# A change to a kernel

A Trainium2 kernel in Tile for eight cores. Each change is traced through the code before it is run; then its result is given, and at the end why.

## The inputs

From the reference program:

~~~python
D_MODEL = 2048
BATCH = 1
SEQ = 256
DEPTH = 1
HEAD_DIM = 128
DIFF_HEADS = D_MODEL // 512
DIFF_V_DIM = 2 * HEAD_DIM
FOX_HEADS = D_MODEL // 256
Q_BLOCK = 128
ROPE_THETA = 10000.0
N_GROUPS = 4
EXPERTS_PER_GROUP = 8
N_EXPERTS = N_GROUPS * EXPERTS_PER_GROUP
TOP_K = 2
EXPERT_FF = D_MODEL // 4
MOE_BLOCK = 128
LN_EPS = 1e-5
DEEPNORM_ALPHA = (2 * DEPTH) ** 0.25
DEEPNORM_BETA = (8 * DEPTH) ** -0.25
DIFF_QK_COLS = DIFF_HEADS * 2 * HEAD_DIM
DIFF_V_COLS = DIFF_HEADS * DIFF_V_DIM
FOX_QK_COLS = FOX_HEADS * HEAD_DIM
FOX_V_COLS = FOX_HEADS * HEAD_DIM
GATE_COLS = 2 * D_MODEL
IN_SIZES = (DIFF_QK_COLS, DIFF_QK_COLS, DIFF_V_COLS, FOX_QK_COLS, FOX_QK_COLS, FOX_V_COLS, FOX_HEADS, GATE_COLS)
IN_COLS = sum(IN_SIZES)
IN_SPLITS = tuple(np.cumsum(IN_SIZES)[:-1].tolist())
VALUE_SEGMENTS = (2, 5)
kernel_name = "hybrid_diffattn_fox_hmoe_deepnorm"
~~~

The reference program's inputs, by name, type and shape, before any split over the cores:

~~~text
x: bfloat16 [1, 256, 2048]
w_in: bfloat16 [1, 2048, 10248]
b_forget: bfloat16 [1, 8]
lam_q1: bfloat16 [1, 128]
lam_k1: bfloat16 [1, 128]
lam_q2: bfloat16 [1, 128]
lam_k2: bfloat16 [1, 128]
diff_norm_g: bfloat16 [1, 4, 256]
w_proj_diff: bfloat16 [1, 1024, 2048]
w_proj_fox: bfloat16 [1, 1024, 2048]
w_out: bfloat16 [1, 2048, 2048]
ln1_g: bfloat16 [1, 2048]
ln1_b: bfloat16 [1, 2048]
w_router_group: bfloat16 [1, 2048, 4]
b_router_group: bfloat16 [1, 4]
w_router_expert: bfloat16 [1, 4, 2048, 8]
b_router_expert: bfloat16 [1, 4, 8]
w_gate: bfloat16 [1, 32, 2048, 512]
w_up: bfloat16 [1, 32, 2048, 512]
w_down: bfloat16 [1, 32, 512, 2048]
ln2_g: bfloat16 [1, 2048]
ln2_b: bfloat16 [1, 2048]
~~~

## The kernel

This version passes the check below.

~~~python
import math
import numpy as np
import ml_dtypes
from concourse import mybir, bass
from concourse.libnrt import PhysicalAddress
from concourse.replica_groups import get_dma_mask_from_physical
BF = mybir.dt.bfloat16
F32 = mybir.dt.float32
FP = mybir.dt.float16
U32 = mybir.dt.uint32
AX = ("core_a", "core_b", "hbm")
AF = mybir.ActivationFunctionType
OP = mybir.AluOpType
XL = mybir.AxisListType
ALL = [list(range(8))]
ALPHA = 2.0 ** 0.25
LAM_INIT = 0.8 - 0.6 * math.exp(0.0)
EPS = 1e-5
SCALE = 128 ** -0.5
CAP = 64
def input_shard_spec():
    return {
        "w_gate": (None, AX, None, None),
        "w_up": (None, AX, None, None),
        "w_down": (None, AX, None, None),
        "w_proj_diff": (None, None, AX),
        "w_proj_fox": (None, None, AX),
        "w_out": (None, AX, None),
    }
def _tables():
    bf = ml_dtypes.bfloat16
    inv = 10000.0 ** (-np.arange(0, 128, 2, dtype=np.float32) / 128.0)
    ang = np.arange(256, dtype=np.float32)[:, None] * inv[None, :]
    cos = np.concatenate([np.cos(ang), np.cos(ang)], 1).T
    sin = np.concatenate([np.sin(ang), np.sin(ang)], 1).T
    rope = np.zeros((2, 128, 2, 256), np.float32)
    rope[0, :, 0], rope[0, :, 1] = cos, sin
    rope[1, :, 0], rope[1, :, 1] = 1.0, 0.0
    i = np.arange(128)
    ident = np.eye(128, dtype=np.float32)
    rot = np.zeros((128, 128), np.float32)
    for m in range(64):
        rot[m + 64, m] = -1.0
        rot[m, m + 64] = 1.0
    strict = (i[:, None] < i[None, :]).astype(np.float32)
    z = np.zeros((128, 240), np.float32)
    for r in range(8):
        for p in range(16):
            z[r * 16 + p, 112 + p] = 1.0
    s16 = np.zeros((128, 4, 128), np.float32)
    for k in range(4):
        for r in range(128):
            s16[k * 4 + (r // 16) % 4, k, r] = 1.0
    same = ((i[:, None] // 64 == i[None, :] // 64) & (i[:, None] % 16 == i[None, :] % 16)) * 0.25
    iota = np.broadcast_to(np.arange(1, 65, dtype=np.float32)[None], (128, 64))
    iota8 = np.broadcast_to(np.arange(8, dtype=np.float32)[None], (128, 8))
    ch = np.concatenate([ident, rot, strict, same, z, iota, iota8], 1).astype(np.float16)
    s16 = s16[0:16].reshape(16, 512).astype(bf)
    return rope, ch, s16
def kernel(tc, ins, outs):
    nc = tc.nc
    V, S, G, PE, SP = nc.vector, nc.scalar, nc.gpsimd, nc.tensor, nc.sync
    rope_np, ch_np, s16_np = _tables()
    rope_d = nc.inline_tensor(rope_np, name="rope_tab")
    ch_d = nc.inline_tensor(ch_np, name="ch_tab")
    s16_d = nc.inline_tensor(s16_np, name="s16_tab")
    md_np = np.zeros((2, 128, 4), np.float32)
    md_np[0, :, 0] = 1.0
    md_np[1, :, 1] = 1.0
    md_d = nc.inline_tensor(md_np, name="md_tab")
    from contextlib import ExitStack
    es2 = ExitStack()
    with ExitStack() as es:
        es.enter_context(tc.manual_schedule(engines={
            mybir.EngineType.PE, mybir.EngineType.DVE, mybir.EngineType.Activation, mybir.EngineType.SP, mybir.EngineType.Pool}))
        cst = es.enter_context(tc.sbuf_pool(name="cst", bufs=1))
        wp = es.enter_context(tc.sbuf_pool(name="wp", bufs=1))
        big = es.enter_context(tc.sbuf_pool(name="big", bufs=1))
        ps = es.enter_context(tc.psum_pool(name="ps", bufs=8))
        NW = 16
        S_preload = nc.scalar.preload_act_table_set
        DEPTH = 4
        issued = []
        smalls = []
        def spdma(out, in_, throttle=True):
            d = SP.dma_start(out=out, in_=in_)
            if throttle:
                if len(issued) >= DEPTH:
                    tc.add_manual_dep(d.ins, issued[-DEPTH].ins.name,
                                      mybir.DependencyInfo(mybir.DependencyClass.Sync, mybir.DependencyReason.DATA),
                                      reason="bounded prefetch queue")
                issued.append(d)
                if smalls:
                    o, i_ = smalls.pop(0)
                    SP.dma_start(out=o, in_=i_)
            return d
        def W(shape, name, dt=BF):
            return wp.tile(shape, dt, name=name, tag="w", bufs=NW)
        def C(shape, dt, name):
            return cst.tile(shape, dt, name=name)
        def T(shape, dt, name):
            return cst.tile(shape, dt, name=name, tag="t2k", bufs=8)
        def P(shape, dt=F32, name="pb"):
            t = ps.tile([128, 512], F32, name=name, tag="b", bufs=8)
            ap = t[:] if dt == F32 else t[:].bitcast(dt)
            return ap
        x = ins["x"][0]
        w_in = ins["w_in"][0].rearrange("(j p) c -> p j c", p=128)
        nc.scalar.preload_act_table_set("natural_log_exp_and_others")
        ch = C([128, 512 + 312], FP, "ch")
        S.dma_start(out=ch[:], in_=ch_d[:])
        identh, rotm, strict, same_h = (ch[:, k * 128:(k + 1) * 128] for k in range(4))
        selz = ch[:, 512:752]
        identb = C([128, 128], BF, "identb")
        V.tensor_copy(identb[:], identh)
        ident = identb[:]
        x_sb = W([128, 2, 2048], "x_sb")
        for hh in range(2):
            for b in range(2):
                spdma(x_sb[:, b, hh * 1024:(hh + 1) * 1024], x[b * 128:(b + 1) * 128, hh * 1024:(hh + 1) * 1024])
        pid = SP.partition_id()
        pida = S.partition_id()
        wf = C([128, 16, 2], BF, "wf")
        S.dma_start(out=wf[:], in_=w_in[:, :, bass.ds((pida % 4) * 2 + 6144, 2)])
        rope = big.tile([128, 2, 256], F32, name="rope", tag="C", bufs=1)
        S.dma_start(out=rope[:], in_=rope_d[bass.ds(pida // 4, 1)].rearrange("o p a t -> p (o a) t"))
        s16t = C([16, 512], BF, "s16t")
        S.dma_start(out=s16t[:], in_=s16_d[:])
        s16 = s16t[:].rearrange("p (k r) -> p k r", k=4)
        def Cap(shape, dt, name):
            return C(shape, dt, name)[:]
        mask, ones_b, ones_h = Cap([128, 128], BF, "mask"), Cap([128, 128], BF, "ones_b"), Cap([128, 128], FP, "ones_h")
        tri2, same4, nsame4 = Cap([128, 256], F32, "tri2"), Cap([128, 128], F32, "same4"), Cap([128, 128], F32, "nsame4")
        ident_f, epsc = Cap([128, 128], F32, "ident_f"), Cap([128, 4], F32, "epsc")
        iota_f = Cap([128, 72], F32, "iota_f")
        ones_f, iota1, iota8 = tri2[:, 128:256], iota_f[:, 0:64], iota_f[:, 64:72]
        def derive_tables():
            V.memset(ones_b, 1.0)
            V.memset(ones_h, 1.0)
            V.memset(tri2[:, 128:256], 1.0)
            V.memset(epsc, 0.0)
            V.memset(epsc[:, 1:2], EPS)
            V.tensor_scalar(mask, strict, -1e30, None, OP.mult)
            V.tensor_tensor(tri2[:, 0:128], strict, identh, OP.add)
            V.tensor_copy(same4, same_h)
            V.tensor_scalar(nsame4, same_h, -1.0, None, OP.mult)
            V.tensor_copy(ident_f, identh)
            V.tensor_copy(iota_f, ch[:, 752:824])
        base = pid * 256 + (pid // 4) * 2048
        wsec = {}
        def wload(nm, off, bb):
            t = W([128, 16, 256], "w" + nm)
            for hh in range(4):
                spdma(t[:, hh * 4:(hh + 1) * 4, :], w_in[:, hh * 4:(hh + 1) * 4, bass.ds(bb + off, 256)])
            wsec[nm] = t
        md = C([128, 4], F32, "md")
        bfg = C([128, 2], BF, "bfg")
        lamv = T([1, 4, 128], BF, "lamv")
        dng = C([128, 2], BF, "dng")
        xown = C([128, 512], BF, "xown")
        lnp = C([16, 512], BF, "lnp")
        wrr = C([128, 16, 4], BF, "wrr")
        wre = C([128, 4, 16, 8], BF, "wre")
        br = C([1, 40], BF, "br")
        V.memset(br[:, 4:8], -3e38)
        sm_ = smalls.append
        sm_((md[:], md_d[bass.ds(pid // 4, 1)].rearrange("o p a -> p (o a)")))
        sm_((bfg[:], ins["b_forget"][:, bass.ds((pid % 4) * 2, 2)].to_broadcast([128, 2])))
        for k, nm in enumerate(("lam_q1", "lam_k1", "lam_q2", "lam_k2")):
            sm_((lamv[:, k, :], ins[nm][:, :]))
        sm_((dng[:], ins["diff_norm_g"][0][bass.ds(pid % 4, 1)].rearrange("o (e p) -> p (o e)", p=128)))
        sm_((wrr[:], ins["w_router_group"][0].rearrange("(p j) g -> p j g", j=16)))
        for g in range(4):
            sm_((wre[:, g], ins["w_router_expert"][0, g].rearrange("(p j) e -> p j e", j=16)))
        for k, nm in enumerate(("ln1_g", "ln1_b", "ln2_g", "ln2_b")):
            sm_((lnp[k * 4:(k + 1) * 4, :], ins[nm].rearrange("o (q f) -> (o q) f", q=4)))
        for b in range(2):
            sm_((xown[b * 64:(b + 1) * 64, :], x[bass.ds(pid * 16 + b * 128, 16), :].rearrange("p (q f) -> q p f", q=4)))
        sm_((br[:, 0:4], ins["b_router_group"][:, :]))
        sm_((br[:, 8:40], ins["b_router_expert"][:, :, :].rearrange("o g e -> o (g e)")))
        gbase = pid * 256
        wload("k", 1024, base)
        wload("q", 0, base)
        wload("v", 2048, base)
        wload("g0", 6152, gbase)
        wload("g1", 8200, gbase)
        wg2 = [wsec["g0"], wsec["g1"]]
        wpj = W([128, 2, 8, 256], "wpj")
        for k, nm in enumerate(("w_proj_diff", "w_proj_fox")):
            for hh in range(2):
                spdma(wpj[:, k, hh * 4:hh * 4 + 4], ins[nm][0].rearrange("(j p) c -> p j c", p=128)[:, hh * 4:hh * 4 + 4, :])
        wout = W([128, 2, 2048], "wout")
        for hh in range(2):
            for k in range(2):
                spdma(wout[:, k, hh * 1024:(hh + 1) * 1024],
                      ins["w_out"][0, k * 128:(k + 1) * 128, hh * 1024:(hh + 1) * 1024])
        xT = W([128, 16, 256], "xT")
        for jj in range(4):
            tp = P(None, BF, "tp").rearrange("p (j t) -> p j t", j=4)
            for j4 in range(4):
                for b in range(2):
                    j = jj * 4 + j4
                    PE.transpose(tp[:, j4, b * 128:(b + 1) * 128], x_sb[:, b, j * 128:(j + 1) * 128], ident)
            (V.tensor_copy if jj % 2 == 0 else S.copy)(xT[:, jj * 4:(jj + 1) * 4, :], tp)
        derive_tables()
        qk = {}
        pqs = {}
        def proj_qk(nm):
            pq = P(None, F32, "pq").rearrange("p (h t) -> p h t", h=2)
            for h in range(2):
                for j in range(16):
                    PE.matmul(pq[:, h, :], wsec[nm][:, j, h * 128:(h + 1) * 128], xT[:, j, :],
                              start=j == 0, stop=j == 15)
            raw = T([128, 2, 256], FP, "raw" + nm)
            S.copy(raw[:], pq)
            t1 = T([128, 2, 256], F32, "t1" + nm)
            V.tensor_tensor(t1[:], pq, rope[:, 0:1, :].to_broadcast([128, 2, 256]), OP.mult)
            pqs[nm] = (raw, t1)
        def rope_qk(nm):
            raw, t1 = pqs[nm]
            pr = P(None, F32, "pr").rearrange("p (h t) -> p h t", h=2)
            PE.matmul(pr, rotm, raw[:], start=True, stop=True)
            t2 = T([128, 2, 256], F32, "t2" + nm)
            V.tensor_tensor(t2[:], pr, rope[:, 1:2, :].to_broadcast([128, 2, 256]), OP.mult)
            r = C([128, 2, 256], FP, "r" + nm)
            V.tensor_tensor(r[:], t1[:], t2[:], OP.add)
            qk[nm] = r
        proj_qk("k")
        pf = P(None, F32, "pf")
        for b in range(2):
            for j in range(16):
                PE.matmul(pf[:, b * 2:b * 2 + 2], xT[:, j, b * 128:(b + 1) * 128], wf[:, j, :],
                          start=j == 0, stop=j == 15)
        rope_qk("k")
        z = C([128, 4], F32, "zf")
        V.tensor_tensor(z[:].rearrange("p (b h) -> p b h", b=2), pf[:, 0:4].rearrange("p (b h) -> p b h", b=2),
                        bfg[:].unsqueeze(1).to_broadcast([128, 2, 2]), OP.add)
        za = C([128, 4], F32, "za")
        S.activation(za[:], z[:], AF.Abs)
        S.activation(za[:], za[:], AF.Exp, scale=-1.0)
        S.activation(za[:], za[:], AF.Ln, bias=1.0)
        nl = C([128, 4], F32, "nl")
        V.scalar_tensor_tensor(nl[:], z[:], 0.0, za[:], OP.min, OP.subtract)
        V.tensor_scalar(nl[:], nl[:], -1.0 / SCALE, md[:, 1:2], OP.mult, OP.mult)
        nlb = T([128, 4, 128], F32, "nlb")
        V.tensor_copy(nlb[:], nl[:].unsqueeze(2).to_broadcast([128, 4, 128]))
        proj_qk("q")
        lp = T([1, 2, 128], F32, "lp")
        ls = C([1, 8], F32, "ls")
        V.tensor_tensor(lp[:, 0, :], lamv[:, 0, :], lamv[:, 1, :], OP.mult)
        V.tensor_tensor(lp[:, 1, :], lamv[:, 2, :], lamv[:, 3, :], OP.mult)
        V.tensor_reduce(ls[:, 0:2], lp[:], XL.X, OP.add)
        S.activation(ls[:, 2:4], ls[:, 0:2], AF.Exp)
        V.tensor_tensor(ls[:, 4:5], ls[:, 3:4], ls[:, 2:3], OP.subtract)
        V.tensor_scalar(ls[:, 4:5], ls[:, 4:5], -LAM_INIT, None, OP.add)
        pv = P(None, F32, "pv").rearrange("p (b e) -> p b e", b=2)
        v_sb = C([128, 2, 256], FP, "v_sb")
        for b in range(2):
            for j in range(16):
                PE.matmul(pv[:, b, :], xT[:, j, b * 128:(b + 1) * 128], wsec["v"][:, j, :],
                          start=j == 0, stop=j == 15)
            if b == 0:
                rope_qk("q")
        plm = P(None, F32, "plm")
        PE.matmul(plm[:, 0:1], ones_f[0:1, :], ls[:, 4:5], start=True, stop=True)
        sc = C([128, 8], F32, "sc")
        V.tensor_copy(sc[:, 0:1], plm[:, 0:1])
        V.tensor_tensor(sc[:, 1:2], sc[:, 0:1], md[:, 0:1], OP.mult)
        V.tensor_tensor(sc[:, 2:3], sc[:, 1:2], md[:, 1:2], OP.add)
        gm = C([128, 2], F32, "gm")
        V.tensor_scalar(gm[:], dng[:], 1.0 - LAM_INIT, md[:, 0:1], OP.mult, OP.mult)
        V.tensor_scalar(gm[:], gm[:], md[:, 1:2], None, OP.add)
        mdh = C([128, 1], F32, "mdh")
        V.tensor_scalar(mdh[:], md[:, 0:1], -0.5, None, OP.mult)
        S.copy(v_sb[:], pv)
        pgs = {}
        def gate(k, c):
            if c == 0:
                pgs[k] = P(None, F32, "pg").rearrange("p (c t) -> p c t", c=2)
            for j in range(16):
                PE.matmul(pgs[k][:, c, :], wg2[k][:, j, c * 128:(c + 1) * 128], xT[:, j, :], start=j == 0, stop=j == 15)
        AT = [C([128, 2, 256], FP, f"AT{m}") for m in range(2)]
        sps = {}
        for i in range(2):
            n = 128 * (i + 1)
            for h in range(2):
                sp_ = P(None, F32, "sp")
                PE.matmul(sp_[:, 0:n], qk["q"][:, h, i * 128:(i + 1) * 128], qk["k"][:, h, 0:n], start=True, stop=False)
                PE.matmul(sp_[:, 0:n], nlb[:, h, :], tri2[:, 0:n], start=False, stop=False)
                if i == 1:
                    PE.matmul(sp_[:, 128:256], nlb[:, 2 + h, :], tri2[:, 0:128], start=False, stop=False)
                PE.matmul(sp_[:, n - 128:n], ident, mask, start=False, stop=True)
                sps[i, h] = sp_
        gate(0, 0)
        aa, prob, rs = {}, {}, {}
        mxs = {}
        for i in range(2):
            n = 128 * (i + 1)
            for h in range(2):
                sp_ = sps[i, h]
                mx = C([128, 2], F32, f"mx{i}{h}")
                mxs[i, h] = mx
                V.tensor_reduce(mx[:, 0:1], sp_[:, 0:n], XL.X, OP.max)
                V.tensor_scalar(mx[:, 0:1], mx[:, 0:1], -SCALE, None, OP.mult)
                pr_ = big.tile([128, n], F32, name=f"prob{i}{h}", tag="Y", bufs=4)
                S.activation(pr_[:], sp_[:, 0:n], AF.Exp, bias=mx[:, 0:1], scale=SCALE, accum_out=mx[:, 1:2])
                prob[i, h] = pr_
        for i in range(2):
            n = 128 * (i + 1)
            for h in range(2):
                ri = C([128, 1], F32, f"ri{i}{h}")
                V.reciprocal(ri[:], mxs[i, h][:, 1:2])
                rs[i, h] = ri
            cc_ = C([128, 3], F32, f"cc{i}")
            V.tensor_tensor(cc_[:, 0:1], rs[i, 1][:], sc[:, 1:2], OP.mult)
            V.tensor_tensor(cc_[:, 1:2], rs[i, 1][:], sc[:, 2:3], OP.mult)
            V.tensor_tensor(cc_[:, 2:3], rs[i, 0][:], md[:, 0:1], OP.mult)
            for m in range(2):
                tmp = T([128, n], F32, f"tmp{i}{m}")
                S.mul(tmp[:], prob[i, 1][:], cc_[:, m:m + 1])
                a = T([128, n], FP, f"a{i}{m}")
                V.scalar_tensor_tensor(a[:], prob[i, 0][:], rs[i, 0][:] if m == 0 else cc_[:, 2:3], tmp[:], OP.mult, OP.add)
                aa[i, m] = a
        gate(0, 1)
        for i in range(2):
            n = 128 * (i + 1)
            for m in range(2):
                tpa = P(None, FP, "tpa")
                for kt in range(i + 1):
                    PE.transpose(tpa[:, kt * 128:(kt + 1) * 128], aa[i, m][:, kt * 128:(kt + 1) * 128], identh)
                (S.copy if m == 0 else V.tensor_copy)(AT[m][:, 0:i + 1, i * 128:(i + 1) * 128],
                                                      tpa[:, 0:n].rearrange("p (k q) -> p k q", q=128))
        po = P(None, F32, "po").rearrange("p (e q) -> p e q", e=2)
        for m in range(2):
            PE.matmul(po[:, m, :], v_sb[:, 0, m * 128:(m + 1) * 128], AT[m][:, 0, :], start=True, stop=False)
            PE.matmul(po[:, m, 128:256], v_sb[:, 1, m * 128:(m + 1) * 128], AT[m][:, 1, 128:256], start=False, stop=True)
        sq = T([128, 2, 256], BF, "sq")
        S.activation(sq[:], po, AF.Square)
        wrc = T([128, 16, 40], BF, "wrc")
        V.memset(wrc[:, :, 4:8], 0.0)
        V.tensor_copy(wrc[:, :, 0:4], wrr[:])
        V.tensor_copy(wrc[:, :, 8:40].rearrange("p j (g e) -> p j g e", g=4), wre[:].rearrange("p g j e -> p j g e"))
        pws = []
        for hh in range(2):
            pw = P(None, BF, "pw").rearrange("p (j r) -> p j r", j=8)
            for j in range(8):
                PE.transpose(pw[0:40, j, :], wrc[:, hh * 8 + j, :], ident)
            pws.append(pw)
        pss = P(None, F32, "pss")
        for m in range(2):
            PE.matmul(pss[:, 0:256], ones_b, sq[:, m, :], start=m == 0, stop=m == 1)
        rr = T([128, 256], F32, "rr")
        epst = C([128, 1], F32, "epst")
        V.memset(epst[:], EPS)
        S.activation(rr[:], pss[:, 0:256], AF.Ln, bias=epst[:], scale=1.0 / 256)
        S.activation(rr[:], rr[:], AF.Exp, scale=mdh[:])
        gate(1, 0)
        gate(1, 1)
        oT = C([128, 2, 256], FP, "oT")
        for m in range(2):
            V.scalar_tensor_tensor(oT[:, m, :], po[:, m, :], gm[:, m:m + 1], rr[:], OP.mult, OP.mult)
        oA = big.tile([128, 8, 512], FP, name="oA", tag="A", bufs=1)
        rcv = big.tile([128, 2, 2048], FP, name="rcv", tag="C", bufs=1)
        cc1 = es2.enter_context(tc.collective(replica_groups=ALL, shared_outs=[oA[:], rcv[:]], sems=3))
        inc1 = cc1.remote_dma_broadcast_einops(oA[:], oT[:].rearrange("p e t -> p (e t)"), remote_sem=cc1.sems[0], repeat="R p f -> S p R f")
        cc1.wait_inc(cc1.sems[0], inc1, acquire=[oA[:]])
        wrT = W([40, 128, 16], "wrT")
        S_preload("silu_and_others")
        sg = [T([128, 2, 256], F32, f"sg{k}") for k in range(2)]
        S.activation(sg[0][:], pgs[0], AF.Tanh, scale=0.5)
        S.activation(sg[1][:], pgs[1], AF.Tanh, scale=0.5)
        S_preload("exp_and_others")
        for hh in range(2):
            V.tensor_copy(wrT[:, :, hh * 8:(hh + 1) * 8], pws[hh][0:40].rearrange("p j r -> p r j"))
        pw2 = P(None, BF, "pw2")[:, 0:640].rearrange("p (j c) -> p j c", j=16)
        wrTf = wrT[:].rearrange("c p j -> c (p j)")
        gb = C([128, 4, 512], BF, "gb")
        pgb = [P(None, F32, "pgb") for k in range(2)]
        for k in range(2):
            PE.matmul(pgb[k], s16[:, k, :], lnp[:], start=True, stop=True)
        for j in range(16):
            PE.transpose(pw2[:, j, :], wrTf[:, j * 128:(j + 1) * 128], ident[0:40, 0:40])
        for k in range(2):
            V.tensor_scalar(sg[k][:], sg[k][:], 0.5, 0.5, OP.mult, OP.add)
        S.copy(gb[:, 0, :], pgb[0])
        S.copy(gb[:, 1, :], pgb[1])
        wr = C([128, 16, 40], BF, "wr")
        V.tensor_copy(wr[:], pw2)
        pgb = [P(None, F32, "pgb") for k in range(2)]
        for k in range(2):
            PE.matmul(pgb[k], s16[:, 2 + k, :], lnp[:], start=True, stop=True)
            S.copy(gb[:, 2 + k, :], pgb[k])
        def pe_fill(n):
            pd = P(None, F32, "pd")
            for k in range(n):
                PE.matmul(pd, ident, xT[:, 0:2, :].rearrange("p a b -> p (a b)"), start=True, stop=True)
        mT = T([128, 2, 256], FP, "mT")
        pus = [P(None, F32, "pu").rearrange("p (c t) -> p c t", c=2) for k in range(2)]
        for c in range(2):
            for k in range(2):
                for j in range(8):
                    r, e = k * 4 + j // 2, j % 2
                    PE.matmul(pus[k][:, c, :], wpj[:, k, j, c * 128:(c + 1) * 128], oA[:, r, e * 256:(e + 1) * 256],
                              start=j == 0, stop=j == 7)
                V.tensor_tensor(sg[k][:, c], sg[k][:, c], pus[k][:, c], OP.mult)
            V.tensor_tensor(mT[:, c], sg[0][:, c], sg[1][:, c], OP.add)
        pin = big.tile([128, 2, 2048], FP, name="pin", tag="B", bufs=1)
        incs = []
        for b in range(2):
            pms = [P(None, F32, "pm") for n in range(4)]
            for k in range(2):
                for n in range(4):
                    PE.matmul(pms[n], mT[:, k, b * 128:(b + 1) * 128], wout[:, k, n * 512:(n + 1) * 512],
                              start=k == 0, stop=k == 1)
            for n in range(4):
                (V.tensor_copy if n % 2 == 0 else S.copy)(pin[:, b, n * 512:(n + 1) * 512], pms[n])
            incs.append(cc1.remote_dma_broadcast_einops(rcv[:, b], pin[:, b], remote_sem=cc1.sems[1 + b],
                                                        rearrange="R (S p) f -> S (R p) f"))
        xa = T([128, 512], F32, "xa")
        V.tensor_scalar(xa[:], xown[:], ALPHA, None, OP.mult)
        py1 = P(None, F32, "py1")
        PE.matmul(py1, ident_f, xa[:], start=True, stop=False)
        pe_fill(8)
        for b in range(2):
            cc1.wait_inc(cc1.sems[1 + b], incs[b], acquire=[rcv[:, b]])
        es2.close()
        nhalf = C([128, 1], F32, "nhalf")
        V.memset(nhalf[:], -0.5)
        def reduce_k(py, k, rows, stop):
            PE.matmul(py, selz[:, 112 - 16 * k:240 - 16 * k], rows, start=False, stop=stop)
        def stat_ps():
            pst = P(None, F32, "pst")
            PE.matmul(pst[:, 0:3], same4, epsc[:, 0:3], start=True, stop=False)
            return pst
        def layer_norm(py, pst, kg, name, dst):
            st = C([128, 6], F32, "st" + name)
            V.bn_stats(st[:], py)
            mv = C([128, 2], F32, "mv" + name)
            V.bn_aggr(mv[:], st[:])
            PE.matmul(pst[:, 2:3], nsame4, mv[:, 0:1], start=False, stop=False)
            V.scalar_tensor_tensor(mv[:, 1:2], mv[:, 0:1], mv[:, 0:1], mv[:, 1:2], OP.mult, OP.add)
            PE.matmul(pst[:, 0:2], same4, mv[:], start=False, stop=True)
            m2 = C([128, 4], F32, "m2" + name)
            V.tensor_copy(m2[:, 0:3], pst[:, 0:3])
            V.scalar_tensor_tensor(m2[:, 3:4], m2[:, 0:1], m2[:, 2:3], m2[:, 1:2], OP.mult, OP.add)
            rstd = C([128, 1], F32, "rstd" + name)
            G.tensor_tensor(rstd[:], m2[:, 3:4], nhalf[:], OP.pow)
            t = T([128, 512], F32, "lnt" + name)
            V.scalar_tensor_tensor(t[:], py, m2[:, 0:1], gb[:, kg, :], OP.subtract, OP.mult)
            V.scalar_tensor_tensor(dst, t[:], rstd[:], gb[:, kg + 1, :], OP.mult, OP.add)
            return t, rstd
        pst1 = stat_ps()
        for k in range(8):
            reduce_k(py1, k, rcv[:, k // 4, (k % 4) * 512:(k % 4 + 1) * 512], k == 7)
        hb = C([128, 512], FP, "hb")
        t1_, rstd1 = layer_norm(py1, pst1, 0, "1", hb[:])
        hA = big.tile([128, 4096], FP, name="hA", tag="A", bufs=1)
        wc = C([128, 2, 4], F32, "wc")
        cc2 = es2.enter_context(tc.collective(replica_groups=ALL, shared_outs=[hA[:], wc[:]], sems=2))
        inc3 = cc2.remote_dma_broadcast_einops(hA[:], hb[:], remote_sem=cc2.sems[0], repeat="R (k p) f -> S (R p) (k f)", sizes={"k": 8})
        ph = P(None, FP, "ph")
        for f in range(4):
            PE.transpose(ph[:, f * 128:(f + 1) * 128], hb[:, f * 128:(f + 1) * 128], identh)
        hTq = T([128, 4, 4, 32], FP, "hTq")
        phv = ph[:, 0:512].rearrange("p (f b q t) -> p f b q t", f=4, b=2, q=4)
        S.copy(hTq[:, :, :, 16:32], phv[:, :, 1])
        V.tensor_copy(hTq[:, :, :, 0:16], phv[:, :, 0])
        pl = P(None, F32, "pl")
        PE.matmul(pl[0:32, 0:40], ones_b[0:1, 0:32], br[:], start=True, stop=False)
        for f in range(4):
            for q in range(4):
                PE.matmul(pl[0:32, 0:40], hTq[:, f, q, :], wr[:, q * 4 + f, :], start=False, stop=q + f == 6)
        mg = C([32, 8], F32, "mg")
        V.max(mg[:], pl[0:32, 0:8])
        ig = C([32, 8], U32, "ig")
        V.max_index(ig[:], mg[:], pl[0:32, 0:8])
        igf = C([32, 2], F32, "igf")
        V.tensor_copy(igf[:, 0:1], ig[:, 0:1])
        V.tensor_scalar(igf[:, 1:2], mg[:, 0:1], -1.0, None, OP.mult)
        ge = C([32, 5], F32, "ge")
        S.activation(ge[:, 0:4], pl[0:32, 0:4], AF.Exp, bias=igf[:, 1:2], accum_out=ge[:, 4:5])
        oh = C([32, 4], F32, "oh")
        V.tensor_scalar(oh[:], iota8[0:32, 0:4], igf[:, 0:1], None, OP.is_equal)
        sm = T([32, 4, 8], F32, "sm")
        V.tensor_tensor(sm[:], pl[0:32, 8:40].rearrange("p (g e) -> p g e", g=4), oh[:].unsqueeze(2).to_broadcast([32, 4, 8]), OP.mult)
        sel = C([32, 8], F32, "sel")
        V.tensor_reduce(sel[:], sm[:].rearrange("p g e -> p e g"), XL.X, OP.add)
        m8 = C([32, 8], F32, "m8")
        V.max(m8[:], sel[:])
        w12 = C([32, 3], F32, "w12")
        V.tensor_tensor(w12[:, 2:3], m8[:, 1:2], m8[:, 0:1], OP.subtract)
        S.activation(w12[:, 1:2], w12[:, 2:3], AF.Exp)
        S_preload("silu_and_others")
        i8 = C([32, 8], U32, "i8")
        V.max_index(i8[:], m8[:], sel[:])
        i8f = C([32, 2], F32, "i8f")
        V.tensor_copy(i8f[:], i8[:, 0:2])
        V.tensor_scalar(w12[:, 0:1], w12[:, 1:2], 1.0, ge[:, 4:5], OP.add, OP.mult)
        V.reciprocal(w12[:, 0:1], w12[:, 0:1])
        r8 = C([32, 2, 8], F32, "r8")
        V.tensor_scalar(r8[:, 0, :], iota8[0:32, :], i8f[:, 0:1], w12[:, 0:1], OP.is_equal, OP.mult)
        V.tensor_tensor(w12[:, 1:2], w12[:, 1:2], w12[:, 0:1], OP.mult)
        V.tensor_scalar(r8[:, 1, :], iota8[0:32, :], i8f[:, 1:2], w12[:, 1:2], OP.is_equal, OP.mult)
        V.tensor_tensor(r8[:, 0, :], r8[:, 0, :], r8[:, 1, :], OP.add)
        wrt = C([32, 4, 8], F32, "wrt")
        V.tensor_tensor(wrt[:], r8[:, 0:1, :].to_broadcast([32, 4, 8]), oh[:].unsqueeze(2).to_broadcast([32, 4, 8]), OP.mult)
        hf = C([128, 512], F32, "hf")
        V.tensor_scalar(hf[:], t1_[:], rstd1[:], ALPHA, OP.mult, OP.mult)
        V.scalar_tensor_tensor(hf[:], gb[:, 1, :], ALPHA, hf[:], OP.mult, OP.add)
        py2 = P(None, F32, "py2")
        PE.matmul(py2, ident_f, hf[:], start=True, stop=False)
        pst2 = stat_ps()
        pe_fill(8)
        inc4 = cc2.remote_dma_broadcast_einops(wc[:], wrt[:].rearrange("p g e -> p (g e)"), remote_sem=cc2.sems[1],
                                               rearrange="R (b p) (S e) -> S (R p) b e", sizes={"b": 2})
        cc2.wait_inc(cc2.sems[0], inc3, acquire=[hA[:]])
        cc2.wait_inc(cc2.sems[1], inc4, acquire=[wc[:]])
        es2.close()
        mk = C([128, 2, 4], FP, "mk")
        V.tensor_scalar(mk[:], wc[:], 0.0, None, OP.is_gt)
        pp = P(None, F32, "pp")
        PE.matmul(pp[:, 0:8], strict, mk[:].rearrange("p b e -> p (b e)"), start=True, stop=False)
        PE.matmul(pp[:, 4:8], ones_h, mk[:, 0, :], start=False, stop=True)
        pos = C([128, 2, 4], F32, "pos")
        V.scalar_tensor_tensor(pos[:].rearrange("p b e -> p (b e)"), pp[:, 0:8], 1.0,
                               mk[:].rearrange("p b e -> p (b e)"), OP.add, OP.mult)
        sel0 = C([128, 2, 4, CAP], FP, "sel0")
        s0f = sel0[:].rearrange("p b e s -> p (b e) s")
        V.tensor_tensor(s0f, iota1.unsqueeze(1).to_broadcast([128, 8, CAP]),
                        pos[:].rearrange("p b e -> p (b e)").unsqueeze(2).to_broadcast([128, 8, CAP]), OP.is_equal)
        hv = hA[:].rearrange("p (b d) -> p b d", b=2)
        xg = big.tile([128, 16, 4 * CAP], FP, name="xg", tag="C", bufs=1)
        for j2 in range(8):
            px = P(None, F32, "px").rearrange("p (j s) -> p j s", j=2)
            for jj in range(2):
                j = j2 * 2 + jj
                for b in range(2):
                    PE.matmul(px[:, jj, :], hv[:, b, j * 128:(j + 1) * 128], sel0[:, b].rearrange("p e s -> p (e s)"),
                              start=b == 0, stop=b == 1)
            (V.tensor_copy if j2 % 2 == 0 else S.copy)(xg[:, j2 * 2:j2 * 2 + 2, :], px)
        selw = C([128, 2, 4, CAP], FP, "selw")
        V.tensor_tensor(selw[:].rearrange("p b e s -> p (b e) s"), s0f,
                        wc[:].rearrange("p b e -> p (b e)").unsqueeze(2).to_broadcast([128, 8, CAP]), OP.mult)
        ysb = [big.tile([128, 2, 512], FP, name=f"ysb{n}", tag="Y", bufs=4) for n in range(4)]
        sT = C([128, 2, 2, 128], FP, "sT")
        we, wd = {}, {}
        def load_gu(e):
            for nm in ("w_gate", "w_up"):
                src = ins[nm][0, e].rearrange("(j p) f -> p j f", p=128)
                for hh in range(2):
                    t = W([128, 8, 512], f"{nm}{e}{hh}")
                    for h2 in range(4):
                        spdma(t[:, h2 * 2:h2 * 2 + 2, :], src[:, hh * 8 + h2 * 2:hh * 8 + h2 * 2 + 2, :])
                    we[e, nm, hh] = t
        def load_d(e, hh):
            srcd = ins["w_down"][0, e].rearrange("(f p) d -> p f d", p=128)
            t = W([128, 2, 4, 512], f"wd{e}{hh}")
            for n in range(2):
                for h2 in range(2):
                    c0 = (hh * 2 + n) * 512
                    spdma(t[:, n, h2 * 2:h2 * 2 + 2, :], srcd[:, h2 * 2:h2 * 2 + 2, c0:c0 + 512])
            wd[e, hh] = t
        hTs = {}
        def gate_up(e):
            pgu = P(None, F32, "pgu").rearrange("p (g f s) -> p g f s", g=2, f=4)
            for gi, nm in enumerate(("w_gate", "w_up")):
                for j in range(16):
                    for f in range(4):
                        PE.matmul(pgu[:, gi, f, :], we[e, nm, j // 8][:, j % 8, f * 128:(f + 1) * 128],
                                  xg[:, j, e * CAP:(e + 1) * CAP],
                                  start=gi + j + f == 0, stop=(gi, j, f) == (1, 15, 3))
            sl = big.tile([128, 4, CAP], F32, name="sl", tag="sl", bufs=2)
            S.activation(sl[:], pgu[:, 0], AF.Silu)
            hT = big.tile([128, 4, CAP], BF, name="hT", tag="hT", bufs=2)
            V.tensor_tensor(hT[:], sl[:], pgu[:, 1], OP.mult)
            hTs[e] = hT
        def down_pair(e0, c0, c1, py):
            w = c1 - c0
            for f in range(4):
                for e in (e0, e0 + 1):
                    o0 = (e % 2) * 64
                    PE.matmul(py[o0:o0 + 64, 0:w], hTs[e][:, f, :], wd[e, c0 // 1024][:, (c0 // 512) % 2, f, c0 % 512:c0 % 512 + w],
                              start=f == 0, stop=f == 3)
        load_gu(0)
        load_gu(1)
        for hh in range(2):
            load_d(0, hh)
            load_d(1, hh)
        load_gu(2)
        load_gu(3)
        chunks = [(0, 512), (512, 1024), (1024, 1536), (1536, 1792), (1792, 2048)]
        for e in (2, 3):
            for hh in range(2):
                wd[e, hh] = W([128, 2, 4, 512], f"wd{e}{hh}")
        for c0, c1 in chunks:
            for e in (2, 3):
                srcd = ins["w_down"][0, e].rearrange("(f p) d -> p f d", p=128)
                st = wd[e, c0 // 1024][:, (c0 // 512) % 2]
                fs = 2 if c1 - c0 == 512 else 4
                for f0 in range(0, 4, fs):
                    spdma(st[:, f0:f0 + fs, c0 % 512:c0 % 512 + c1 - c0], srcd[:, f0:f0 + fs, c0:c1])
        gate_up(0)
        pT = P(None, FP, "pT")
        for pr2 in range(2):
            for b in range(2):
                k = pr2 * 2 + b
                PE.transpose(pT[:, k * 128:(k + 1) * 128], selw[:, b, pr2 * 2:pr2 * 2 + 2, :].rearrange("p e s -> p (e s)"), identh)
        gate_up(1)
        V.tensor_copy(sT[:].rearrange("p a b t -> p (a b t)"), pT[:, 0:512])
        for n in range(4):
            py = P(None, F32, "pyd")
            down_pair(0, n * 512, n * 512 + 512, py)
            (V.tensor_copy if n % 2 == 0 else S.copy)(ysb[n][:, 0, :], py)
        gate_up(2)
        gate_up(3)
        pin2_ = big.tile([128, 4, 2, 512], FP, name="pin2", tag="B", bufs=1)
        rcv2_ = big.tile([128, 4, 2, 512], FP, name="rcv2", tag="A", bufs=1)
        pin2 = [pin2_[:, n] for n in range(4)]
        rcv2 = [rcv2_[:, n] for n in range(4)]
        fin = big.tile([128, 8, 512], BF, name="fin", tag="C", bufs=1)
        cc3 = es2.enter_context(tc.collective(replica_groups=ALL, shared_outs=[rcv2_[:], fin[:]], sems=len(chunks) + 1))
        incs, pms = [], {}
        def comb(c, k):
            c0, c1 = chunks[c]
            n, o, w = c0 // 512, c0 % 512, c1 - c0
            if k == 0:
                pms[c] = [P(None, F32, "pc") for b in range(2)]
            for b in range(2):
                PE.matmul(pms[c][b][:, 0:w], sT[:, k, b, :], ysb[n][:, k, o:o + w], start=k == 0, stop=k == 1)
        comb(0, 0)
        for c, (c0, c1) in enumerate(chunks):
            n, o, w = c0 // 512, c0 % 512, c1 - c0
            py = P(None, F32, "pyd")
            down_pair(2, c0, c1, py)
            V.tensor_copy(ysb[n][:, 1, o:o + w // 2], py[:, 0:w // 2])
            S.copy(ysb[n][:, 1, o + w // 2:o + w], py[:, w // 2:w])
            if c + 1 < len(chunks):
                comb(c + 1, 0)
            comb(c, 1)
            for b in range(2):
                (V.tensor_copy if b == 0 else S.copy)(pin2[n][:, b, o:o + w], pms[c][b][:, 0:w])
            incs.append(cc3.remote_dma_broadcast_einops(rcv2[n][:, :, o:o + w], pin2[n][:, :, o:o + w],
                                                        remote_sem=cc3.sems[c], rearrange="R (S p) b f -> S (R p) b f"))
        for c, (c0, c1) in enumerate(chunks):
            n, o, w = c0 // 512, c0 % 512, c1 - c0
            cc3.wait_inc(cc3.sems[c], incs[c], acquire=[rcv2[n][:, :, o:o + w]])
            for b in range(2):
                reduce_k(py2[:, o:o + w], b * 4 + n, rcv2[n][:, b, o:o + w], c == len(chunks) - 1 and b == 1)
        ob = T([128, 512], BF, "ob")
        layer_norm(py2, pst2, 2, "2", ob[:])
        phys_of = {}
        for ph_ in range(128):
            phys_of[PhysicalAddress.from_phys(ph_).to_logical()] = PhysicalAddress.from_phys(ph_)
        fsem = cc3.sems[len(chunks)]
        for arm in tc.SwitchCoreId([mybir.EngineType.Pool, mybir.EngineType.SP, mybir.EngineType.Activation], n=128):
            r = arm.logical % 8
            first = arm.logical - r
            dst = phys_of[first]
            mask_ = get_dma_mask_from_physical(arm.pa.phys, dst.phys)
            cc3.remote_dma(fin[:, r, :], ob[:], remote_sem=fsem, pid=dst.pnc, routing_id=dst.rid, dma_engine_mask=mask_)
            if r == 0:
                total = sum(bin(get_dma_mask_from_physical(phys_of[first + k].phys, dst.phys)).count("1") for k in range(8))
                cc3.wait_inc(fsem, total, acquire=[fin[:]])
                for k in range(8):
                    b, q = k // 4, k % 4
                    (SP if k % 2 == 0 else S).dma_start(
                        out=outs[0][0, b * 128:(b + 1) * 128, q * 512:(q + 1) * 512].rearrange("(r p) f -> p r f", p=16),
                        in_=fin[k * 16:(k + 1) * 16])
        es2.close()
~~~

## The check

Each version is built for the chip and then run in the instruction-level simulator with its race detector on. The run must end, and the outputs must be finite and agree with the reference within bounds. A version can fail by a data race, a semaphore race, a deadlock, NaN or inf, wrong values, a read of memory that it has not written, or a refusal by the build. The simulator fills memory that was never written with NaN and refuses most reads of bytes that still belong to an earlier tile. Tile gives a tile its slot at its first write; tiles of one tag take their slots in the order in which the code first writes them, while other ready work may be reordered; a deadlock over slots is found when the kernel is built.

## Change 1, to the kernel above

~~~diff
--- before.py
+++ after.py
@@ -8,6 +8,7 @@
 F32 = mybir.dt.float32
 FP = mybir.dt.float16
 U32 = mybir.dt.uint32
+I32 = mybir.dt.int32
 AX = ("core_a", "core_b", "hbm")
 AF = mybir.ActivationFunctionType
 OP = mybir.AluOpType
@@ -18,6 +19,7 @@
 EPS = 1e-5
 SCALE = 128 ** -0.5
 CAP = 64
+LIM = 64
 def input_shard_spec():
     return {
         "w_gate": (None, AX, None, None),
@@ -520,7 +522,9 @@
         V.tensor_scalar(mk[:], wc[:], 0.0, None, OP.is_gt)
         pp = P(None, F32, "pp")
         PE.matmul(pp[:, 0:8], strict, mk[:].rearrange("p b e -> p (b e)"), start=True, stop=False)
-        PE.matmul(pp[:, 4:8], ones_h, mk[:, 0, :], start=False, stop=True)
+        PE.matmul(pp[:, 4:8], ones_h, mk[:, 0, :], start=False, stop=False)
+        PE.matmul(pp[:, 8:12], ones_h, mk[:, 0, :], start=False, stop=False)
+        PE.matmul(pp[:, 8:12], ones_h, mk[:, 1, :], start=False, stop=True)
         pos = C([128, 2, 4], F32, "pos")
         V.scalar_tensor_tensor(pos[:].rearrange("p b e -> p (b e)"), pp[:, 0:8], 1.0,
                                mk[:].rearrange("p b e -> p (b e)"), OP.add, OP.mult)
@@ -528,6 +532,12 @@
         s0f = sel0[:].rearrange("p b e s -> p (b e) s")
         V.tensor_tensor(s0f, iota1.unsqueeze(1).to_broadcast([128, 8, CAP]),
                         pos[:].rearrange("p b e -> p (b e)").unsqueeze(2).to_broadcast([128, 8, CAP]), OP.is_equal)
+        cnt = C([1, 1], F32, "cnt")
+        V.tensor_reduce(cnt[:], pp[0:1, 8:12], XL.X, OP.max)
+        cnt_i = C([1, 1], I32, "cnt_i")
+        V.tensor_copy(cnt_i[:], cnt[:])
+        wov = C([128, 2, 4], F32, "wov")
+        V.scalar_tensor_tensor(wov[:], pos[:], float(LIM), wc[:], OP.is_gt, OP.mult)
         hv = hA[:].rearrange("p (b d) -> p b d", b=2)
         xg = big.tile([128, 16, 4 * CAP], FP, name="xg", tag="C", bufs=1)
         for j2 in range(8):
@@ -612,10 +622,50 @@
             down_pair(0, n * 512, n * 512 + 512, py)
             (V.tensor_copy if n % 2 == 0 else S.copy)(ysb[n][:, 0, :], py)
         gate_up(2)
+        pin2_ = big.tile([128, 4, 2, 512], FP, name="pin2", tag="B", bufs=1)
+        G.memset(pin2_[:], 0.0)
+        pin2 = [pin2_[:, n] for n in range(4)]
+        n_max = nc.values_load(cnt_i[0:1, 0:1], engines=[mybir.EngineType.PE, mybir.EngineType.DVE, mybir.EngineType.Activation, mybir.EngineType.SP],
+                               min_val=0, max_val=256)
+        with tc.If(n_max > LIM):
+            hTa = W([128, 16, 256], "hTa", FP)
+            wt = [W([128, 8, 512], f"ov{k}") for k in range(6)]
+            pb = [P(None, F32, f"ovp{k}") for k in range(4)]
+            pyo = P(None, F32, "pyo")
+            ha = T([128, 4, 256], FP, "ha")
+            sa = T([128, 2, 256], F32, "sa")
+            for j4 in range(4):
+                pt = pb[j4].bitcast(FP).rearrange("p (j t) -> p j t", j=4)
+                for j in range(4):
+                    for b in range(2):
+                        PE.transpose(pt[:, j, b * 128:(b + 1) * 128], hv[:, b, (j4 * 4 + j) * 128:(j4 * 4 + j + 1) * 128], identh)
+                V.tensor_copy(hTa[:, j4 * 4:(j4 + 1) * 4, :], pt)
+            pv2 = [t.rearrange("p (f t) -> p f t", f=2) for t in pb]
+            for e in range(4):
+                for gi, nm in enumerate(("w_gate", "w_up")):
+                    src = ins[nm][0, e].rearrange("(j p) f -> p j f", p=128)
+                    for hh in range(2):
+                        S.dma_start(out=wt[gi * 2 + hh][:], in_=src[:, hh * 8:(hh + 1) * 8, :])
+                srcd = ins["w_down"][0, e].rearrange("(f p) d -> p f d", p=128)
+                wdv = [wt[4 + hh][:].rearrange("p a b -> p (a b)").rearrange("p (f d) -> p f d", f=4) for hh in range(2)]
+                for hh in range(2):
+                    S.dma_start(out=wdv[hh], in_=srcd[:, :, hh * 1024:(hh + 1) * 1024])
+                for gi in range(2):
+                    for f in range(4):
+                        for j in range(16):
+                            PE.matmul(pv2[gi * 2 + f // 2][:, f % 2, :], wt[gi * 2 + j // 8][:, j % 8, f * 128:(f + 1) * 128],
+                                      hTa[:, j, :], start=j == 0 and f % 2 == 0, stop=j == 15 and f % 2 == 1)
+                for k in range(2):
+                    S.activation(sa[:], pv2[k], AF.Silu)
+                    V.tensor_tensor(ha[:, 2 * k:2 * k + 2, :], sa[:], pv2[2 + k], OP.mult)
+                for b in range(2):
+                    for n in range(4):
+                        for f in range(4):
+                            PE.matmul(pyo, ha[:, f, b * 128:(b + 1) * 128], wdv[n // 2][:, f, (n % 2) * 512:(n % 2 + 1) * 512],
+                                      start=f == 0, stop=f == 3)
+                        V.scalar_tensor_tensor(pin2[n][:, b, :], pyo, wov[:, b, e:e + 1], pin2[n][:, b, :], OP.mult, OP.add)
         gate_up(3)
-        pin2_ = big.tile([128, 4, 2, 512], FP, name="pin2", tag="B", bufs=1)
-        rcv2_ = big.tile([128, 4, 2, 512], FP, name="rcv2", tag="A", bufs=1)
-        pin2 = [pin2_[:, n] for n in range(4)]
+        rcv2_ = W([128, 4, 2, 512], "rcv2", FP)
         rcv2 = [rcv2_[:, n] for n in range(4)]
         fin = big.tile([128, 8, 512], BF, name="fin", tag="C", bufs=1)
         cc3 = es2.enter_context(tc.collective(replica_groups=ALL, shared_outs=[rcv2_[:], fin[:]], sems=len(chunks) + 1))
@@ -625,8 +675,10 @@
             n, o, w = c0 // 512, c0 % 512, c1 - c0
             if k == 0:
                 pms[c] = [P(None, F32, "pc") for b in range(2)]
+                for b in range(2):
+                    PE.matmul(pms[c][b][:, 0:w], identh, pin2[n][:, b, o:o + w], start=True, stop=False)
             for b in range(2):
-                PE.matmul(pms[c][b][:, 0:w], sT[:, k, b, :], ysb[n][:, k, o:o + w], start=k == 0, stop=k == 1)
+                PE.matmul(pms[c][b][:, 0:w], sT[:, k, b, :], ysb[n][:, k, o:o + w], start=False, stop=k == 1)
         comb(0, 0)
         for c, (c0, c1) in enumerate(chunks):
             n, o, w = c0 // 512, c0 % 512, c1 - c0
~~~

### Trace

1. Hunks in order.
- `I32` and `LIM = 64`: constants.
- `pp`: columns 8:12 of the same bank gain two matmuls; the old stop moves to the last one.
- `cnt`, `cnt_i`, `wov`: three new tiles in pool `cst`.
- `pin2_`: moved before `gate_up(3)`, still tag "B", zeroed by `G.memset`.
- `values_load` and `tc.If(n_max > LIM)`: seven "w" tiles, five PSUM banks, two "t2k" tiles, DMAs from the ACT queue.
- `rcv2_`: moved from tag "A" to tag "w".
- `comb`: an identity matmul of `pin2` opens each group, and the `k == 0` matmul no longer starts it.

2. `pp`. The first matmul on 0:8 has start=True. The Trainium skill's PSUM page says that this clears the bits of the whole 2 KiB bank on the written quadrants. The first write of 8:12, with start=False, therefore finds clear bits and overwrites; the second, with `mk[:, 1, :]`, adds. Columns 4:8 were set by the strict matmul, so `ones_h` by `mk[:, 0]` still adds there. Every row of 8:12 holds the count over all 256 tokens for each of the four local experts. `pos` reads only 0:8, with unchanged values. This closes.

3. `cnt`. `pp[0:1, 8:12]` is [1,4] in PSUM, reduced by max on the Vector engine into fp32 SBUF; then a cast to int32. Counts are exact integers up to 256, within `min_val=0, max_val=256`. `cnt_i` is written before the load, and Tile draws that dependence. `wov` is (pos > 64) * wc with shapes [128,2,4] throughout, all SBUF and all starting in the same quadrant. `iota1` runs 1..64, so sel0 serves pos 1..64 and wov serves pos 65 and above. There is no overlap and no gap.

4. Space in `cst`: does the growth still fit? Fixed tags:
- "w" 16 × 8192 = 131072.
- "t2k" 8 × 2048 = 16384.
- A, B, C at 8192 each = 24576.
- Y 4 × 2048 = 8192.
- sl 2 × 1024 and hT 2 × 512 = 3072.
- Sum 183296.

Large `cst` tiles:
- ch 1648, identb 256, wf 64, s16t 1024, the three 128-wide 16-bit tables 768, tri2 1024.
- same4, nsame4 and ident_f 1536, epsc and iota_f about 304.
- xown and lnp 2048, wrr 128, wre 1024, rk and rq 2048.
- v_sb 1024, AT 2048, oT 1024, gb 4096, wr 1280, hb 1024, hf 2048, sel0, selw and sT 3072.
- Sum about 27488.

The small tiles, rounded to 32 bytes each, come to about 1680. The total is about 212464 against about 212,800. The three additions take 96 bytes at that rounding, leaving about 250. `rcv2_` is 4·2·512·2 = 8192 bytes, exactly a "w" slot. It fits narrowly, subject to the builder's actual rounding.

5. "w" slots, by first write:
- 1–10: x_sb, wk, wq, wv, wg0, wg1, wpj, wout, xT, wrT.
- 11–14 gate/up 0, 15–18 gate/up 1, 19–22 the w_down tiles of experts 0 and 1.
- 23–26 gate/up 2, 27–30 gate/up 3, 31–34 w_down of 2 and 3.

All of these are first written before the If in code order. In the If, hTa is 35 and `wt` is 36–41; `rcv2_` is 42. Could a slot be held by something waiting behind the If? Live across it are 27–30 (`gate_up(3)`) and 31–34 (`down_pair(2, ...)`): eight. Seven plus eight is 15, and `rcv2_` makes 16. In rotation, 35–38 take the slots of 19–22, last read by `down_pair(0, ...)`; 39–41 take 23–25 and 42 takes 26, last read by `gate_up(2)`. Every one of those readers stands before the If. Loads 27–34 need gate/up 0 and 1 freed, also before it. No cycle.

6. PSUM slots. `py2` and `pst2` are open until the end: two of eight. `pb` takes four and `pyo` one: seven. pT, the pyd tiles and pgu of expert 2 have readers before the If. At the main loop `comb` opens two pc for c and two for c+1, plus pyd: 5 + 2 = 7, the same peak as before. No shortage.

7. "t2k": `ha` is 4·256·2 = 2048 and `sa` 2·256·4 = 2048 bytes, within the slot size. The earlier users hTq, sm and lnt1 have finished reads; `ob` comes later. Closes.

8. Body of the If. `pb[j4].bitcast(FP)` gives 1024 columns, viewed [128,4,256]; the eight transposes fill 2048 bytes, and `V.tensor_copy` evacuates before the bank is reused, by Tile's dependence. Gate f=0 starts its bank, and f=1 with start=False falls on cleared bits; banks 0,1 are gate and 2,3 are up, matching `pv2[k]` and `pv2[2 + k]`. Each instruction takes one PSUM tensor input: `sa` and `pv2[2+k]`, then `pyo` and `pin2`. `wdv` is 4096 elements as 4 × 1024. ACT order per expert is six DMAs, then two Silu; the next expert's DMAs wait for PE's reads of this expert, and PE waits only on earlier ACT and Vector work. No cycle. Silu is in the set preloaded after w12.

9. Is the arm taken? 256 tokens with two choices over 32 experts average 16 per expert. The previous version drops any token past 64 and passes, so the count should be below 65 and the arm skipped. Tiles first written there have no reader outside it. `pin2_`, which has one, is zeroed outside.

10. The conditional's engines. Inside work PE, DVE and ACT, all in `engines=`, and SP also has the register. Pool has no instruction inside and needs no branch. Whether Tile equalises semaphore counts between the taken and skipped arms for an engine outside the list is builder behaviour, not printed; Tile owns all semaphores, and the existing `SwitchCoreId` names a subset of engines too, though that alone proves nothing about `If`.

11. `pin2_` on "B": the earlier holder `pin` is read by cc1's sends, and Tile orders the memset after its release. GpSimd writes SBUF, not PSUM, so the operand is legal. `comb(c, 0)` reads `pin2[n][:, b, o:o + w]`, and the copies after `comb(c, 1)` overwrite exactly that range. For c = 0 the columns are 0:512; for c = 3, n = 3 and 0:256; for c = 4, n = 3 and 256:512. Chunks never overlap, so `comb(c + 1, 0)` cannot read a result already copied. The identity group starts the bank, and k = 0 and k = 1 add to it; with zeros the sum is unchanged.

12. `rcv2_` and cc3. The tile is in `shared_outs`, whose opening stands after the If, so peers' writes are admitted under the same collective handshake as before, now gated on slot 26's readers in `gate_up(2)`. hA keeps tag "A" for `hv`, with no successor to take it. `fin` still follows xg on "C", whose last reader is `gate_up(3)`. Waits and increments per chunk are untouched.

13. Weighing. No certain fault was found. The riskiest new access is `rcv2_` taking the sixteenth "w" slot while remote cores write it, closed by `gate_up(2)` preceding it and by cc3 opening afterwards. What remains is builder behaviour around `tc.If` with Pool outside, and the tight `cst` total. The forecast is a pass.

Verdict before the run: it passes the check (chance of passing: 71 in 100).

### Result

The version passed the check.

## Why change 1 passed

A near version deadlocked:

~~~text
concourse.bass_interp.DeadlockException: Deadlock detected!
Tile pt_1537 (needed by I-1535, BassTileConditionalBlock from kernel.py::630) is waiting for a slot of tag 'b' of pool 'ps' (bufs=8); only 2 of that tag's slots are held (by pst_869, py2_867), but this control-flow block can't start until as many are free as its body uses.
If the tiles on a line above must be live at the same time, raise bufs= for their tag or give some of them another tag.
Core 0, ins I-2374, InstMatmult from kernel.py::579 deadlocked waiting for instruction I-1535, BassTileConditionalBlock from kernel.py::630 to start in instruction I-2374
[cut]
~~~

From that version to this one:

~~~diff
--- before.py
+++ after.py
@@ -626,41 +626,41 @@
         G.memset(pin2_[:], 0.0)
         pin2 = [pin2_[:, n] for n in range(4)]
-        n_max = nc.values_load(cnt_i[0:1, 0:1], engines=[mybir.EngineType.PE, mybir.EngineType.DVE, mybir.EngineType.Activation],
+        n_max = nc.values_load(cnt_i[0:1, 0:1], engines=[mybir.EngineType.PE, mybir.EngineType.DVE, mybir.EngineType.Activation, mybir.EngineType.SP],
                                min_val=0, max_val=256)
         with tc.If(n_max > LIM):
             hTa = W([128, 16, 256], "hTa", FP)
+            wt = [W([128, 8, 512], f"ov{k}") for k in range(6)]
+            pb = [P(None, F32, f"ovp{k}") for k in range(4)]
+            pyo = P(None, F32, "pyo")
+            ha = T([128, 4, 256], FP, "ha")
+            sa = T([128, 2, 256], F32, "sa")
             for j4 in range(4):
-                pt = P(None, FP, "pt").rearrange("p (j t) -> p j t", j=4)
+                pt = pb[j4].bitcast(FP).rearrange("p (j t) -> p j t", j=4)
                 for j in range(4):
                     for b in range(2):
                         PE.transpose(pt[:, j, b * 128:(b + 1) * 128], hv[:, b, (j4 * 4 + j) * 128:(j4 * 4 + j + 1) * 128], identh)
                 V.tensor_copy(hTa[:, j4 * 4:(j4 + 1) * 4, :], pt)
+            pv2 = [t.rearrange("p (f t) -> p f t", f=2) for t in pb]
             for e in range(4):
-                acc = []
-                for nm in ("w_gate", "w_up"):
-                    halves = [P(None, F32, "ov").rearrange("p (f t) -> p f t", f=2) for _ in range(2)]
+                for gi, nm in enumerate(("w_gate", "w_up")):
                     src = ins[nm][0, e].rearrange("(j p) f -> p j f", p=128)
-                    wt = [W([128, 8, 512], f"ov{nm}{e}{hh}") for hh in range(2)]
                     for hh in range(2):
-                        S.dma_start(out=wt[hh][:], in_=src[:, hh * 8:(hh + 1) * 8, :])
+                        S.dma_start(out=wt[gi * 2 + hh][:], in_=src[:, hh * 8:(hh + 1) * 8, :])
+                srcd = ins["w_down"][0, e].rearrange("(f p) d -> p f d", p=128)
+                wdv = [wt[4 + hh][:].rearrange("p a b -> p (a b)").rearrange("p (f d) -> p f d", f=4) for hh in range(2)]
+                for hh in range(2):
+                    S.dma_start(out=wdv[hh], in_=srcd[:, :, hh * 1024:(hh + 1) * 1024])
+                for gi in range(2):
                     for f in range(4):
                         for j in range(16):
-                            PE.matmul(halves[f // 2][:, f % 2, :], wt[j // 8][:, j % 8, f * 128:(f + 1) * 128], hTa[:, j, :],
-                                      start=j == 0 and f % 2 == 0, stop=j == 15 and f % 2 == 1)
-                    acc.append(halves)
-                ha = T([128, 4, 256], FP, f"ha{e}")
+                            PE.matmul(pv2[gi * 2 + f // 2][:, f % 2, :], wt[gi * 2 + j // 8][:, j % 8, f * 128:(f + 1) * 128],
+                                      hTa[:, j, :], start=j == 0 and f % 2 == 0, stop=j == 15 and f % 2 == 1)
                 for k in range(2):
-                    sa = T([128, 2, 256], F32, f"sa{e}{k}")
-                    S.activation(sa[:], acc[0][k], AF.Silu)
-                    V.tensor_tensor(ha[:, 2 * k:2 * k + 2, :], sa[:], acc[1][k], OP.mult)
-                srcd = ins["w_down"][0, e].rearrange("(f p) d -> p f d", p=128)
-                wt = [W([128, 4, 1024], f"ovd{e}{hh}") for hh in range(2)]
-                for hh in range(2):
-                    S.dma_start(out=wt[hh][:], in_=srcd[:, :, hh * 1024:(hh + 1) * 1024])
+                    S.activation(sa[:], pv2[k], AF.Silu)
+                    V.tensor_tensor(ha[:, 2 * k:2 * k + 2, :], sa[:], pv2[2 + k], OP.mult)
                 for b in range(2):
                     for n in range(4):
-                        pyo = P(None, F32, "pyo")
                         for f in range(4):
-                            PE.matmul(pyo, ha[:, f, b * 128:(b + 1) * 128], wt[n // 2][:, f, (n % 2) * 512:(n % 2 + 1) * 512],
+                            PE.matmul(pyo, ha[:, f, b * 128:(b + 1) * 128], wdv[n // 2][:, f, (n % 2) * 512:(n % 2 + 1) * 512],
                                       start=f == 0, stop=f == 3)
                         V.scalar_tensor_tensor(pin2[n][:, b, :], pyo, wov[:, b, e:e + 1], pin2[n][:, b, :], OP.mult, OP.add)
~~~

The easiest place to break was the entry of `with tc.If(n_max > LIM):`. The deciding rule comes from the near version's message: a control-flow block "can't start until as many are free as its body uses".

`py2` and `pst2` stay held across the block, so six of the eight slots of tag "b" are free. The passing body creates its PSUM tiles once: `pb = [P(None, F32, f"ovp{k}") for k in range(4)]` and `pyo = P(None, F32, "pyo")`. That is five, and 5 + 2 = 7 fits 8.

The near version called `P` inside its loops: four `pt`, four `ov` per expert (16) and eight `pyo` per expert (32), 52 tiles in all. The message shows `pt_1537` waiting with only `pst_869` and `py2_867` held, so the body's demand exceeded six. How the builder counts that demand is not printed. A matmul on PE, I-2374, then waited for the block to start.

The other tags shrank too. "w" went from 25 tiles to seven, with eight slots held by live weights and 16 in all; "t2k" went from 12 to two, in eight slots. The message names only "b". The same diff adds SP to `engines`; nothing in the message points at it.

On a chip. No chip run of this version is shown, and a pass in the simulator leaves that open.

The trace in hindsight. The forecast was right. Step 6 decided it: two held plus five in the block is seven of eight, and the message confirms the two holders. It counted tiles live together and never asked for the block's entry condition, which is the message's rule. Step 5's seven "w" tiles beside eight live ones also meets that rule. Step 4's total recounts to 212576 with the additions, about 250 under the roughly 212,800 available. Step 9 rests on a guess: the printed lines bound no expert's count at 64, and a passing check does not prove it. Step 10 rested on unprinted builder behaviour; the pass settles that this build and run accept Pool outside `engines`. Step 13 ranked `rcv2_` as the riskiest place and left the block's PSUM demand unranked. No second fault was named.

To carry over. When a change puts tiles inside a Tile `tc.If` and slots of a pool tag are held across the block, all by tiles that the body does not use (here `py2` and `pst2`), count every tile of that tag that the body uses, loops included, against `bufs` minus the slots held, because the block can't start until as many are free as its body uses. Creating the tiles once before the body's loops and reusing them keeps that demand small.
